# A change to a kernel

A Trainium2 kernel in raw Bass. Each change is traced through the code before it is run; then its result is given, and at the end why.

## The inputs

From the reference program:

~~~python
D_MODEL = 2048
BATCH = 1
SEQ = 256
DEPTH = 2
HEAD_DIM = 128
N_MIX_HEADS = D_MODEL // HEAD_DIM
N_ATTN_HEADS = 3 * N_MIX_HEADS // 4
N_SGU_GROUPS = N_MIX_HEADS - N_ATTN_HEADS
SGU_GROUP = HEAD_DIM
ATTN_WIDTH = N_ATTN_HEADS * HEAD_DIM
SGU_WIDTH = N_SGU_GROUPS * SGU_GROUP
MIX_IN = 3 * ATTN_WIDTH + 2 * SGU_WIDTH
CHUNK = 128
DILATED_BRANCHES = ((128, 1), (512, 4), (2048, 16))
BRANCH_BLOCK = 128
ROPE_THETA = 500000.0
ROPE_DIM = HEAD_DIM // 4
CONV_WIDTH = 3
D_FF = -(-8 * D_MODEL // (3 * 256)) * 256
N_EVEN = (DEPTH + 1) // 2
N_ODD = DEPTH // 2
EPS = 1e-6
kernel_name = "hybrid_dilated_attn_sgu_shortconv_adaln"
_drawn_inputs = setup_inputs
def setup_inputs(seed: int = 0) -> dict:
    key = jax.random.key(seed)
    ks = jax.random.split(key, 20)
    nrm = jax.random.normal
    f32 = jnp.float32
    d = D_MODEL
    x = nrm(ks[0], (BATCH, SEQ, d), f32)
    c = nrm(ks[1], (BATCH, d), f32)
    positions = (jnp.arange(SEQ, dtype=jnp.int32)[None, :]
                 + jax.random.randint(ks[2], (BATCH, 1), 0, 4096, dtype=jnp.int32))
    ada_w = nrm(ks[3], (DEPTH, d, 6 * d), f32) * (0.5 * d ** -0.5)
    ada_b = nrm(ks[4], (DEPTH, 6 * d), f32) * 0.02
    norm_mix = 1.0 + 0.02 * nrm(ks[5], (DEPTH, d), f32)
    norm_ffn = 1.0 + 0.02 * nrm(ks[6], (DEPTH, d), f32)
    ab_w_in = nrm(ks[7], (N_EVEN, d, MIX_IN), f32) * d ** -0.5
    sgu_w = nrm(ks[8], (N_EVEN, N_SGU_GROUPS, CHUNK, CHUNK), f32) * CHUNK ** -0.5
    sgu_b = 1.0 + 0.1 * nrm(ks[9], (N_EVEN, N_SGU_GROUPS, CHUNK), f32)
    ab_w_out = nrm(ks[10], (N_EVEN, ATTN_WIDTH + SGU_WIDTH, d), f32) * (ATTN_WIDTH + SGU_WIDTH) ** -0.5
    conv_w_in = nrm(ks[11], (N_ODD, d, 3 * d), f32) * d ** -0.5
    conv_w = nrm(ks[12], (N_ODD, CONV_WIDTH, d), f32) * CONV_WIDTH ** -0.5
    conv_w_out = nrm(ks[13], (N_ODD, d, d), f32) * d ** -0.5
    ffn_w_gate = nrm(ks[14], (DEPTH, d, D_FF), f32) * d ** -0.5
    ffn_w_up = nrm(ks[15], (DEPTH, d, D_FF), f32) * d ** -0.5
    ffn_w_down = nrm(ks[16], (DEPTH, D_FF, d), f32) * D_FF ** -0.5
    final_norm = 1.0 + 0.02 * nrm(ks[17], (d,), f32)
    return {"x": x, "c": c, "positions": positions, "ada_w": ada_w, "ada_b": ada_b,
            "norm_mix": norm_mix, "norm_ffn": norm_ffn, "ab_w_in": ab_w_in,
            "sgu_w": sgu_w, "sgu_b": sgu_b, "ab_w_out": ab_w_out,
            "conv_w_in": conv_w_in, "conv_w": conv_w, "conv_w_out": conv_w_out,
            "ffn_w_gate": ffn_w_gate, "ffn_w_up": ffn_w_up, "ffn_w_down": ffn_w_down,
            "final_norm": final_norm}
def setup_inputs(seed=0):
    import zlib
    import numpy as np
    out = dict(_drawn_inputs(seed))
    spreads = {}
    factors = {'norm_mix': 4.439, 'norm_ffn': 6.395, 'sgu_b': 4.6, 'final_norm': 2.832}
    for name, (base, spread) in spreads.items():
        noise = np.random.default_rng([zlib.crc32(name.encode()), seed]).standard_normal(out[name].shape)
        drawn = base * np.exp(spread * noise) if base else spread * noise
        out[name] = __import__('jax').numpy.asarray(drawn.astype(out[name].dtype))
    for name, factor in factors.items():
        out[name] = (out[name] * factor).astype(out[name].dtype)
    return out
~~~

## The kernel

This version passes the check below. Parts that the changes do not touch are left out, as marked.

~~~python
from contextlib import ExitStack
import numpy as np
import concourse.bass as bass
from concourse import mybir
F32 = mybir.dt.float32
F32R = mybir.dt.float32r
I32 = mybir.dt.int32
ALU = mybir.AluOpType
ACT = mybir.ActivationFunctionType
AX_X = mybir.AxisListType.X
P = 128
D = 2048
S = 256
KT = D // P
# ... lines 15 to 17 left out
COLS = 512
# ... lines 19 to 32 left out
HIGH = 6
ADA_SLOTS = 6
ADA_COLS = 1024
SH_M, SC_M, G_M, SH_F, SC_F, G_F = range(6)
U_IN, U_OUT, U_F0, U_CI, U_CO, U_F1, U_END = 0, 44, 60, 192, 240, 256, 388
PIECES = 2 * U_END
Q, K, V, SG_U, SG_V = (0, 1, 2), (3, 4, 5), (6, 7, 8), 9, 10
# ... lines 40 to 50 left out
KEPT = {c: n for n, c in enumerate((0, 3, 1, 4, 2, 5, 9, 10))}
# ... lines 52 to 69 left out
GROUP_END[G_CI], GROUP_END[G_F1] = U_CI + 6, U_F1 + 6
# ... lines 71 to 90 left out
ADA = ([(0, SH_M, q) for q in range(4)] + [(0, G_M, n) for n in range(2)]
       + [(0, SH_F, q) for q in range(4)] + [(0, G_F, n) for n in range(2)]
       + [(1, w, n) for w in (SC_M, SH_M, SC_F, G_M, SH_F, G_F) for n in range(2)])
QUARTERS = 4
QUARTER_OF = {j: (k, q) for k, w in ((0, SH_M), (1, SH_F)) for q in range(4) for j in (ADA.index((0, w, q)),)}
GATES = ((0, G_M), (0, G_F), (1, G_M), (1, G_F))
OPS = [(j, k) for j in range(len(ADA)) for k in range(KT)]
ANGLES_AT, TRIG_AT = 3, 5
REDUCE_AT = {9: 1, 17: 2, 25: 3}
def is_row(j):
    return ADA[j][1] in (G_M, G_F)
def halves(j):
    return 1 if j in QUARTER_OF else 2
def cols_done(layer, which, n):
    j = ADA.index((layer, which, n))
    return COLS_BEFORE[j, halves(j) - 1] + 1
def rows_done(layer, which, n):
    return ROWS_BEFORE[ADA.index((layer, which, n)), 1] + 1
def norm_mod(k, layer, which, q):
# ... lines 110 to 116 stand in the diff
            return a0 + (a1 - a0) * (max(u, u0) - u0) // (u1 - u0)
SCORE_UNIT = (32, 33, 34, 35, 36, 37, 39, 40, 41, 42, 43, 44)
U_SG = 45
SCORE_AT = {u: n for n, u in enumerate(SCORE_UNIT)}
QK_TURNS = ((30, 0, 0, 0), (31, 0, 1, 0), (32, 0, 0, 1), (33, 0, 1, 1), (34, 1, 0, 0), (35, 1, 1, 0),
            (36, 1, 0, 1), (37, 1, 1, 1), (38, 2, 0, 0), (39, 2, 1, 0), (40, 2, 0, 1), (41, 2, 1, 1))
QK_TURNS = tuple(sorted(QK_TURNS))
QK_AT = {u: [b for b, q in enumerate(QK_TURNS) if q[0] == u] for u in range(U_SG + 2)}
QK_INDEX = {q[1:]: b for b, q in enumerate(QK_TURNS)}
BOUNDARY = [u + d for u in (U_F0, U_CI, U_F1) for d in (-2, -1, 0, 1)]
ADA_REDUCE = {}
for j in range(QUARTERS, len(ADA)):
    u = next(u for u in range(U_END) if ada_to(u) > OPS.index((j, KT - 1))) + 2
    free = [v for v in range(u, U_END) if v - 4 not in SCORE_UNIT and v not in BOUNDARY and not (is_row(j) and v - 4 in BOUNDARY)]
    ADA_REDUCE[j] = tuple(free[:halves(j)])
F_TURNS = {max(ADA_REDUCE[j][0], U_F0 + q + 1): q for j, (k, q) in QUARTER_OF.items() if k and q}
ADA_AT = {u: [(j, n) for j, at in ADA_REDUCE.items() for n, v in enumerate(at) if v == u] for u in range(U_END)}
REDUCED = [(q, 0) for q in range(QUARTERS)] + [r for u in range(U_END) for r in ADA_AT[u]]
RED_INDEX = {r: n for n, r in enumerate(REDUCED)}
ROWS_BEFORE = {r: sum(is_row(j) for j, n in REDUCED[:i]) for i, r in enumerate(REDUCED)}
COLS_BEFORE = {r: i - ROWS_BEFORE[r] for i, r in enumerate(REDUCED)}
RES = ([(G_OUT + n, n, t, n == 3) for n in range(4) for t in range(2)]
       + [(gate_group(0, 5) + 2 + n, n, t, False) for n in range(4) for t in range(2)]
       + [(gate_group(0, 10) + 2 + n, n, t, n == 3) for n in range(4) for t in range(2)]
       + [(G_CO + n, n, t, n == 3) for n in range(4) for t in range(2)]
       + [(gate_group(1, 5) + 2 + n, n, t, False) for n in range(4) for t in range(2)]
       + [(gate_group(1, 10) + 2 + n, n, t, n == 3) for n in range(4) for t in range(2)])
RES_GATE = ((0, G_M), (0, G_F), (0, G_F), (1, G_M), (1, G_F), (1, G_F))
R_OUT, R_F0, R_CO, R_F1 = 0, 8, 24, 32
BY_VE = [sum(r[3] for r in RES[:i]) for i in range(len(RES) + 1)]
# ... lines 147 to 155 stand in the diff
    return sum(done), len(done) - sum(done)
def heads_by(u):
    return sum(v + 4 <= u for v in SCORE_UNIT)
def acc_bank(g, t):
    return 2 * (g % 2) + t
def mod_column(layer, which, n):
    return 6 * KT * layer + KT * which + n
def decoder_kernel(nc, x_in, c_col, pos, ada_w, ada_b, g_mix, g_ffn, w_in, sgu_w, sgu_b, w_out,
                   conv_in, conv_w, conv_out, ff_gate, ff_up, ff_down, g_fin, freq_in, ident_in,
                   mask_in, out):
    with ExitStack() as ctx:
        def sb(name, shape, dt=F32):
            return ctx.enter_context(nc.sbuf_tensor(name, shape, dt))
        def sems(names):
            return [ctx.enter_context(nc.semaphore(n)) for n in names.split()]
        ARENA = 68
        sb("arena", [P, ARENA * 256])
# ... lines 173 to 175 left out
        xns = [at("xn0", 52, [3, COLS])] + 4 * [at("xn", 0, [3, COLS])]
        hfs = [at("hf0", 58, [3, COLS])] + 4 * [at("hf", 6, [3, COLS])]
        kept = at("kept", 0, [len(KEPT), 2, COLS])
        mixed = at("mixed", 0, [KT, 2 * S], F32R)
# ... lines 180 to 200 left out
        h = sb("h", [P, KT, 2 * S], F32R)
        final = nc.alloc_sbuf_tensor_at("final", [P, 8, COLS], F32, offset=nc.sbuf_base - KT * 2 * S * 4)
# ... lines 203 to 213 left out
        mod = sb("mod", [P, 12 * KT])
        adab = sb("adab", [P, 12 * KT])
        gain = sb("gain", [P, 4, KT])
        gsc = sb("gsc", [P, KT])
        cact = sb("cact", [P, KT])
        cwt = sb("cwt", [P, 3, KT])
# ... lines 220 to 234 left out
        ps = ctx.enter_context(nc.psum_tensor("ps", [P, 8, COLS], F32))
        Q_BANK, S_BANK, P_BANK, O_BANK, ADA_BANK = 4, 5, 6, 7, 7
# ... lines 237 to 243 left out
        ada_step, ada_init, red_done, mod_done, row_done = sems("ada_step ada_init red_done mod_done row_done")
# ... lines 245 to 249 left out
        xn_ready, turned, hf_ready, hf_ve, h_hi, h_ready = sems("xn_ready turned hf_ready hf_ve h_hi h_ready")
        front_hi, front_ready = sems("front_hi front_ready")
        rope_step, rope_ready, qk_turned, qk_copied = sems("rope_step rope_ready qk_turned qk_copied")
        sc_done, sc_used, mx_done, nmx_ready, e_done, rden_done, p_ready = sems(
            "sc_done sc_used mx_done nmx_ready e_done rden_done p_ready")
        pt_done, pt_copied, o_done, o_hi, o_ready = sems("pt_done pt_copied o_done o_hi o_ready")
        seeded, cols_summed = sems("seeded cols_summed")
        gelu_ready, mix_done, gated_ready, sg_turned, sg_hi, sg_ready = sems(
            "gelu_ready mix_done gated_ready sg_turned sg_hi sg_ready")
        y_turned, tap0, tap1, conv_ready = sems("y_turned tap0 tap1 conv_ready")
        gb_turned, cv_ready, cv_hi, cv_done = sems("gb_turned cv_ready cv_hi cv_done")
        act_turned, act_hi, act_ready = sems("act_turned act_hi act_ready")
        gained, out_ready, out_act = sems("gained out_ready out_act")
        N_CONST = 10
        def consumed(engine, v):
            if v in CLOSING:
                engine.wait_ge(acc_done[1], CLOSING[v] + 1)
            else:
                engine.wait_ge(piece_used, USED_TO[v + 1])
        def summed(engine, a):
# ... lines 270 to 279 stand in the diff
            t, q = TURNS[k][i]
            return h[:, 4 * q + m0:4 * q + m1, S * low + P * t:S * low + P * t + P]
        def columns_of(v, j):
            layer, which, n = ADA[j]
            return v[:, :].rearrange("p (w f) -> p w f", f=KT)[:, which:which + 2, 4 * n:4 * n + 4]
        def half_columns(v, j, n):
            layer, which, q = ADA[j]
            col = mod_column(layer, which, 8 * q + 4 * n)
            return v[:, col:col + 4]
        def row_columns(j, n):
            first = ADA_COLS * ADA[j][2] + COLS * n
            return slice(first, first + COLS)
        def kept_of(c, t):
            return kept[:, KEPT[c], t, :] if c in KEPT else vtok[:, t, COLS * (c - 6):COLS * (c - 5)]
        def fkept_of(c, w):
            return fkept[:, 2 * (2 - c) + w] if c < 3 else fkept3[:, w]
        def whole(engine, c):
            for t in range(2):
                freed(engine, LAST[c], t)
        def freed(engine, g, t):
            engine.wait_ge(acc_free[acc_bank(g, t)], g // 2 + 1)
# ... lines 301 to 345 left out
        def _(sp):
# ... lines 347 to 368 left out
            for a in range(ADA_SLOTS, KT):
# ... lines 370 to 372 left out
            for u in range(U_END):
# ... lines 374 to 378 left out
                if u == U_F1 + 8:
# ... lines 380 to 389 left out
        def _(pool):
# ... lines 391 to 416 left out
            for u in range(U_F0):
# ... lines 418 to 428 left out
        def _(sa):
# ... lines 430 to 439 left out
            def row_high_part(u):
                for j, n in ADA_AT.get(u + 1, ()):
                    if is_row(j):
                        gate = GATES.index(ADA[j][:2])
# ... lines 444 to 446 left out
                        summed(sa, OPS.index((j, KT - 1)))
# ... lines 448 to 474 left out
                sa.wait_ge(ms_ready, 2 * k + t + 1)
                nc.scalar.activation(std[:, t:t + 1], ms[:, t:t + 1], ACT.Sqrt, bias=eps[:, 0:1], scale=1.0 / D)\
                    .then_inc(std_ready, 1)
            def norm_xn(k, i):
                t, q = TURNS[k][i]
                sa.wait_ge(rstd_ready, 2 * k + t + 1)
                if i >= 3:
                    sa.wait_ge(turned, 8 * k + i - 2)
                nc.scalar.activation(xns[k][:, i % 3, :], x[:, t, COLS * q:COLS * q + COLS], ACT.Identity,
                                     scale=rstd[:, t:t + 1]).then_inc(xn_ready, 1)
            def norm_scaled(k, i, layer, sh, blocks=range(4)):
                t, q = TURNS[k][i]
                sa.wait_ge(turned, 8 * k + i + 1)
                sa.wait_ge(gsc_ready, norm_gain(k, q))
                sa.wait_ge(mod_done, norm_mod(k, layer, sh, q))
                if 8 * k + i >= 3:
                    sa.wait_ge(h_ready, 8 * k + i - 2)
# ... lines 492 to 498 stand in the diff
                nc.scalar.activation(h_of(k, i, 0, 4, 0), hf_of(k, i, 0, 4), ACT.Copy).then_inc(h_hi, 1)
            def norm_front(k, i, layer, sh):
# ... lines 501 to 508 stand in the diff
                if m is not None:
                    sa.wait_ge(o_done, m + 1)
                    nc.scalar.activation(mixed[:, m, 0:S], ps[:, O_BANK, 0:S], ACT.Copy).then_inc(o_hi, 1)
            def norm_quarter(q):
                for i in (2 * q, 2 * q + 1):
                    if q:
                        norm_scaled(0, i, 0, SH_M)
                        norm_hi(0, i)
                    else:
                        norm_front(0, i, 0, SH_M)
                for i in (2 * q + 3, 2 * q + 4):
                    if i < 8:
                        norm_xn(0, i)
            def keep_visit(v, t):
                if v not in BEFORE or v in SEEDED:
                    evict(kept_of(VISITS[v][0], t), v, t)
                if v + 2 < G_OUT and v + 2 in SEEDED:
                    seed(kept_of(VISITS[v + 2][0], t), v + 2, t, BEFORE[v + 2])
            def norm(k, layer, sh, u):
                nc.scalar.activation(warm[:, k - 1:k], eps[:, 1:2], ACT.Sqrt)
                hi_next(u - 2, 0)
                hi_next(u - 2, 1)
                square(NORM_RES[k] + 6)
# ... lines 532 to 542 stand in the diff
                hi_next(u + 1, 0)
                hi_next(u + 1, 1)
                norm_later(k, layer, sh, 2)
            def norm_later(k, layer, sh, q):
                for i in (2 * q, 2 * q + 1):
                    if i + 2 < 8:
                        norm_xn(k, i + 2)
                    norm_scaled(k, i, layer, sh)
            def norm_first(u):
                nc.scalar.activation(warm[:, 0:1], eps[:, 1:2], ACT.Sqrt)
                hi_next(u - 2, 0)
                hi_next(u - 2, 1)
                square(NORM_RES[1] + 6)
# ... lines 556 to 566 stand in the diff
                for half in HALVES:
                    nd, nu = len(half), 8 * len(half)
                    silu_at, prod_at, turn_at = chunk_frames(f, half)
                    for n in range(nu + 4 * nd):
                        if u0 + (2 if f else 0) <= u + n < u0 + FEED_UNITS - 2:
                            hi_next(u + n, 0)
                            if n in silu_at:
                                c = silu_at[n]
                                for t in range(2):
                                    if c:
                                        freed(sa, gate_group(f, c - 1) + 1, t)
                                    evict(silu[:, t, :], gate_group(f, c), t, ACT.Silu)
                            if f == 0 and u == u0 and n < 8 * F_VISITED:
                                for t in range(2):
                                    if n < 6 * F_VISITED:
                                        k, c, w = F_UNITS[n]
                                        evict(fkept_of(c, w)[:, t, :], G_F0 + n, t)
                                    if 2 * F_VISITED <= n + 2 < 8 * F_VISITED:
# ... lines 585 to 587 left out
                            if f and u + n == u0 + 3:
                                norm_later(3, 1, SH_F, 3)
                            if u + n in F_TURNS:
                                q = F_TURNS[u + n]
                                for i in (2 * q, 2 * q + 1):
                                    norm_scaled(1, i, 0, SH_F)
                                for i in (2 * q + 3, 2 * q + 4):
                                    if i < 8:
                                        norm_xn(1, i)
# ... lines 597 to 625 left out
            for i in range(3):
                norm_xn(0, i)
# ... lines 628 to 632 left out
            for n in range(U_SG + 2):
                v = VISIT_AT.get(n)
                hi_next(n, 0)
                for t in range(2):
                    if v is not None:
# ... lines 638 to 651 left out
                if m is not None:
                    sa.wait_ge(rden_done, m + 1)
                    for q, (a, b) in enumerate(((0, P), (P, 3 * P))):
                        nc.scalar.activation(prob[:, m % 2, a:b], prob[:, m % 2, a:b], ACT.Identity,
# ... lines 656 to 664 left out
                if m is not None:
# ... lines 666 to 671 left out
                if m is not None:
# ... lines 673 to 693 left out
            norm_first(U_F0)
            feed(0, U_F0)
            norm(2, 1, SH_M, U_CI)
            for n in range(2, 51):
                u, g = U_CI + n, G_CI + n // 4
# ... lines 699 to 711 left out
                if n == 3:
                    norm_later(2, 1, SH_M, 3)
                if i < 4 and step in (9, 10):
# ... lines 715 to 718 left out
                    for m in range(2):
                        k = 2 * b + m
                        nc.scalar.activation(taps[:, k % 4, :], ps[:, 4 + b % 2, S * m:S * m + S], ACT.Identity,
# ... lines 722 to 736 left out
            norm(3, 1, SH_F, U_F1)
            feed(1, U_F1)
# ... lines 739 to 743 left out
            for n in range(2):
                sa.wait_ge(gained, 3 + n + 1)
                nc.scalar.activation(final[:, 4 + n, :], final[:, 4 + n, :], ACT.Identity, scale=rstd[:, 1:2]).then_inc(out_act, 1)
        @block.vector
        def _(ve):
# ... lines 749 to 757 left out
            def ada_op(a):
# ... lines 759 to 773 left out
                else:
                    if k:
                        ve.wait_ge(ada_step, KT * j + k)
                    nc.vector.scalar_tensor_tensor(out=to, in0=src, scalar=c, in1=to, op0=ALU.mult, op1=ALU.add)\
                        .then_inc(ada_step, 1)
            def ada_ops(u):
                for a in range(ada_to(u - 1), ada_to(u)):
                    ada_op(a)
# ... lines 782 to 824 left out
                ve.wait_ge(std_ready, 2 * k + t + 1)
                nc.vector.reciprocal(rstd[:, t:t + 1], std[:, t:t + 1]).then_inc(rstd_ready, 1)
            def low_part(k, i, m0, m1):
                nc.vector.tensor_tensor(h_of(k, i, m0, m1, 1), hf_of(k, i, m0, m1), h_of(k, i, m0, m1, 0).bitcast(F32),
                                        ALU.subtract).then_inc(front_ready if m1 == 2 else h_ready, 1)
            def norm_lo(k, i):
                if k:
                    scaled(ve, k, i)
                    nc.vector.tensor_copy(h_of(k, i, 0, 4, 0), hf_of(k, i, 0, 4)).then_inc(h_hi, 1)
                ve.wait_ge(h_hi, 8 * k + i + 1)
                low_part(k, i, 0, 4)
            def norm_scaled(k, i, layer, sh, blocks):
                t, q = TURNS[k][i]
                ve.wait_ge(turned, 8 * k + i + 1)
                ve.wait_ge(gsc_ready, norm_gain(k, q))
                ve.wait_ge(mod_done, norm_mod(k, layer, sh, q))
                for m in blocks:
# ... lines 842 to 848 stand in the diff
                    norm_scaled(k, i, layer, sh, range(2))
                    scaled(ve, k, i, 2)
# ... lines 851 to 860 stand in the diff
                scale_gain(layer, sh + 1, 0, of)
                scale_gain(layer, sh + 1, 1, of)
                lo_next(u - 2, 0)
                residual(NORM_RES[k] + 6)
                mean(k, 0)
                inverse(k, 0)
                lo_next(u - 2, 1)
                norm_front(k, 0, layer, sh)
                residual(NORM_RES[k] + 7)
                lo_next(u - 1, 0)
                mean(k, 1)
                inverse(k, 1)
                lo_next(u - 1, 1)
                norm_front(k, 1, layer, sh)
                lo_next(u, 0)
# ... lines 876 to 886 stand in the diff
            def residual(r):
                g, n, t, on_ve = RES[r]
                layer, which = RES_GATE[r // 8]
                ve.wait_ge(acc_done[t], g + 1)
                ve.wait_ge(row_done, rows_done(layer, which, n // 2))
                if r >= 2 and RES[r - 2][3]:
                    ve.wait_ge(x_ve, BY_VE[r - 1])
                elif r >= 2:
                    ve.wait_ge(x_pool, BY_POOL[r - 1])
                nc.vector.tensor_tensor(tmp[:, r % 2, :], ps[:, acc_bank(g, t), :], grow[:, COLS * n:COLS * n + COLS],
                                        ALU.mult).then_inc(acc_free[acc_bank(g, t)], 1)
                if on_ve:
                    freed(ve, g, t)
                    ve.wait_ge(x_pool, BY_POOL[r])
                    xs = x[:, t, COLS * n:COLS * n + COLS]
                    nc.vector.tensor_tensor(xs, xs, tmp[:, r % 2, :], ALU.add).then_inc(x_ve, 1)
            def norm_first(u):
                lo_next(u - 2, 0)
                residual(NORM_RES[1] + 6)
                mean(1, 0)
                inverse(1, 0)
                lo_next(u - 2, 1)
                norm_front(1, 0, 0, SH_F)
                residual(NORM_RES[1] + 7)
                lo_next(u - 1, 0)
                mean(1, 1)
# ... lines 913 to 920 stand in the diff
                    nd, nu = len(half), 8 * len(half)
                    silu_at, prod_at, turn_at = chunk_frames(f, half)
                    for n in range(nu + 4 * nd):
                        if u0 + (2 if f else 0) <= u + n < u0 + FEED_UNITS - 2:
                            lo_next(u + n, 0)
                            if n in prod_at:
                                c = prod_at[n]
                                g = gate_group(f, c) + 1
                                for t in range(2):
                                    e = 2 * (CHUNKS * f + c) + t
                                    freed(ve, g - 1, t)
                                    if e >= 2:
                                        ve.wait_ge(act_turned, e - 1)
                                    ve.wait_ge(acc_done[t], g + 1)
                                    nc.vector.tensor_tensor(prod[:, t, :], ps[:, acc_bank(g, t), :], silu[:, t, :],
                                                            ALU.mult).then_inc(acc_free[acc_bank(g, t)], 1)
                            if n >= nu and (n - nu) % nd == nd - 1:
                                r = (R_F0, R_F1)[f] + (8 if half[0] else 0) + 2 * ((n - nu) // nd)
# ... lines 939 to 946 stand in the diff
                                    k = 4 * (c - half[0])
                                    ve.wait_ge(act_hi, 2 * (CHUNKS * f + c) + t + 1)
                                    nc.vector.tensor_tensor(act[:, k:k + 4, S + P * t:S + P * t + P],
                                                            ps[:, 4 + t, :].rearrange("p (m t) -> p m t", m=4),
                                                            act[:, k:k + 4, P * t:P * t + P].bitcast(F32), ALU.subtract)\
                                        .then_inc(act_ready, 1)
                            keep_mod(u + n)
                            ada_ops(u + n)
                            if u + n in F_TURNS:
                                norm_lo(1, 2 * F_TURNS[u + n])
                                norm_lo(1, 2 * F_TURNS[u + n] + 1)
                    u += nu + 4 * nd
            def head_lo(n):
                m = SCORE_AT.get(n - 4)
                if m is not None:
                    ve.wait_ge(o_hi, m + 1)
                    nc.vector.tensor_tensor(mixed[:, m, S:2 * S], ps[:, O_BANK, 0:S], mixed[:, m, 0:S].bitcast(F32),
# ... lines 964 to 970 left out
            def angle(n, ins):
                ins.then_inc(ang_step, 1)
# ... lines 973 to 988 left out
            for a in range(KT):
# ... lines 990 to 1004 left out
            for n in range(U_SG + 2):
                m = SCORE_AT.get(n - 1)
                if m is not None:
# ... lines 1008 to 1010 left out
                if m is not None:
# ... lines 1012 to 1048 left out
                ada_ops(n)
# ... lines 1050 to 1052 left out
            for n in range(U_SG + 2 - U_OUT, 14):
# ... lines 1054 to 1057 left out
                        residual(R_OUT + 2 * m + 1)
                lo_next(U_OUT + n, 1)
                head_lo(U_OUT + n)
                keep_mod(U_OUT + n)
                ada_ops(U_OUT + n)
            norm_first(U_F0)
            feed(0, U_F0)
            norm(2, 1, SH_M, 1, U_CI)
            for n in range(2, 51):
                u, g = U_CI + n, G_CI + n // 4
                i, step = n // 12, n % 12
                lo_next(u, 0)
                if i < 4 and step == 7:
                    for t in range(2):
                        ve.wait_ge(acc_done[t], g + 1)
                        freed(ve, g - 1, t)
                        if i:
                            ve.wait_ge(y_turned, 2 * i)
# ... lines 1076 to 1083 stand in the diff
                        for m in range(2):
                            k = 2 * b + m
                            if d == 1:
                                ve.wait_ge(tap0, 2 * b + 2)
                            else:
                                ve.wait_ge(tap1, k + 1)
                            nc.vector.scalar_tensor_tensor(
                                out=taps[:, k % 4, d:S], in0=ps[:, 4 + b % 2, S * m:S * m + S - d],
                                scalar=cwt[:, 2 - d, k:k + 1], in1=taps[:, k % 4, d:S], op0=ALU.mult, op1=ALU.add)\
                                .then_inc((tap1, conv_ready)[d - 1], 1)
                if i and step == 1:
                    for p in range(2):
                        b = 2 * (i - 1) + p
                        ve.wait_ge(gb_turned, b + 1)
                        ve.wait_ge(conv_ready, 2 * b + 2)
                        nc.vector.tensor_tensor(convd[:, 2 * p:2 * p + 2, :],
                                                ps[:, 6 - 2 * p, :].rearrange("p (m t) -> p m t", m=2),
# ... lines 1101 to 1108 left out
                ada_ops(u)
            for n in range(3, 14):
# ... lines 1111 to 1116 left out
                ada_ops(U_CO + n)
            norm(3, 1, SH_F, 3, U_F1)
            feed(1, U_F1)
# ... lines 1120 to 1148 left out
        def _(pe):
            def half_unit(u, g, t, first, last, of, k0, half):
# ... lines 1151 to 1155 left out
                for k in range(2):
# ... lines 1157 to 1162 left out
                    ins = nc.tensor.matmul(to, low, whi[v % HIGH][:, k, :], start=False, stop=end, skip_group_check=on)
                if last and half == 1:
                    ins.then_inc(acc_done[t], 1)
                elif t == 1:
                    ins.then_inc(piece_used, 1)
            def begin(g, t):
                if g in SEEDED:
                    pe.wait_ge(seeded, 2 * SEEDED.index(g) + t + 1)
                elif g >= 2:
                    freed(pe, g - 2, t)
            def unit(u, g, n, nu, of, ready=None, value=None, k0=None):
                by_tokens = ((0, 0), (1, 0), (0, 1), (1, 1))
                by_pieces = ((0, 0), (0, 1), (1, 0), (1, 1))
                for half, t in by_tokens if n == nu - 1 else by_pieces:
                        if n == 0 and half == 0:
                            begin(g, t)
                        if ready is front_ready:
                            pe.wait_ge((h_ready if half else front_ready), value(t))
                        elif ready is not None and half == 0:
                            pe.wait_ge(ready, value(t))
                        half_unit(u, g, t, n == 0 and g not in SEEDED, n == nu - 1, of, 4 * n if k0 is None else k0, half)
            def tokens_unit(u, g, t, n, nu, of, k0=None, between=None, front=None):
                if n == 0:
                    begin(g, t)
                for half in range(2):
                    if front is not None:
                        pe.wait_ge((front_ready, h_ready)[half], (2 * front + t, 8 * front + t)[half] + 1)
                    half_unit(u, g, t, n == 0, n == nu - 1, of, 4 * n if k0 is None else k0, half)
                    if half == 0 and between is not None:
# ... lines 1192 to 1196 left out
            def ready_sums(j, n):
                summed(pe, OPS.index((j, KT - 1)))
# ... lines 1199 to 1203 left out
            def reduce_cols(j):
                pe.wait_ge(ones_ready, 1)
                sums = ready_sums(j, 0)
                for n in range(8):
                    ins = nc.tensor.matmul(ps[:, ADA_BANK, COLS - 8 + n:COLS - 7 + n], sums[:, P * n:P * n + P],
                                           ones_r[:, 0:1].bitcast(F32), start=True, stop=True)
                ins.then_inc(red_done, 1)
            def turn_cols(j, n):
                sums = ready_sums(j, n)
                for m in range(4):
                    col = COLS * n + P * m
                    ins = turn(ps[:, ADA_BANK, P * m:P * m + P], sums[:, col:col + P])
                ins.then_inc(red_done, 1)
# ... lines 1217 to 1222 left out
                                 start=False, stop=True).then_inc(red_done, 1)
            def idle_work(n):
                pe.wait_ge(ones_ready, 1)
                for _ in range(n):
                    nc.tensor.matmul(ps[:, acc_bank(1, 1), :].rearrange("p (m q) -> p m q", m=4), ones_r[:, :],
                                     ones_r[:, :].unsqueeze(1).to_broadcast([P, 4, P]), start=True, stop=True)
            def reduce_ada(u):
                for j, n in ADA_AT[u]:
                    if heads_by(u):
                        pe.wait_ge(o_ready, min(HEADS, heads_by(u)))
                    if is_row(j):
                        reduce_row(j, n)
                    elif j in QUARTER_OF:
                        reduce_cols(j)
                    else:
                        turn_cols(j, n)
            def turn(to, src):
# ... lines 1240 to 1250 stand in the diff
                tokens_unit(u + 1, g + 1, 0, 0, 4, h, None, (k, 1))
                tokens_unit(u, g, 1, 0, 4, h, None, (k, 2), k)
                tokens_unit(u + 1, g + 1, 1, 0, 4, h, None, (k, 3))
                for n in range(2, 8):
                    q = n // 2
                    if n in (2, 4):
                        norm_turn(k, n + 2)
                        norm_turn(k, n + 3)
                    unit(u + n, g + n % 2, q, 4, h, None if n % 2 else h_ready, lambda t: 8 * k + 2 * q + t + 1)
                    reduce_ada(u + n)
            def feed(f, u0):
                u = u0
                for half in HALVES:
                    nd, nu = len(half), 8 * len(half)
                    silu_at, prod_at, turn_at = chunk_frames(f, half)
                    for n in range(nu + 4 * nd):
                        if f == 0 and u == u0 and n < 8 * F_VISITED:
                            k, c, w = F_UNITS[n]
                            if n == 0:
                                tokens_unit(u0, G_F0, 0, 0, 1, h, front=1)
                                tokens_unit(u0 + 1, G_F0 + 1, 0, 0, 1, h, None, (1, 1))
                                tokens_unit(u0, G_F0, 1, 0, 1, h, front=1)
                                tokens_unit(u0 + 1, G_F0 + 1, 1, 0, 1, h)
                            elif n > 1:
                                unit(u0 + n, G_F0 + n, 0, 1, h, h_ready, lambda t: 8 + 2 * k + t + 1, 4 * k)
                        elif u + n >= u0 + 8:
# ... lines 1277 to 1289 left out
                        if f == 0 or u + n >= u0 + 8:
# ... lines 1291 to 1293 left out
                            if n in turn_at:
                                c = turn_at[n]
                                for t in range(2):
# ... lines 1297 to 1300 left out
                                    for m in range(4):
                                        ins = turn(ps[:, 4 + t, P * m:P * m + P], prod[:, t, P * m:P * m + P])
                                    ins.then_inc(act_turned, 1)
                            reduce_ada(u + n)
                    u += nu + 4 * nd
            def out_unit(n):
# ... lines 1307 to 1312 left out
                unit(U_OUT + n, G_OUT + m, ks.index(k), 4, mixed, ready, lambda t: value, 4 * k)
            def heads_out(n):
                m = SCORE_AT.get(n - 4)
                if m is not None:
# ... lines 1317 to 1330 left out
            for k in range(7, 11):
                summed(pe, OPS.index((0, k)))
                idle_work(3)
            norm_turn(0, 0)
            for k in range(12, 15):
                summed(pe, OPS.index((0, k)))
# ... lines 1337 to 1340 left out
            for n in range(U_SG + 2):
                if n < 44:
                    v, c, k = IN_UNITS[n]
                    ks = VISITS[v][1]
                    unit(n, v, ks.index(k), len(ks), h, (h_ready if k else front_ready) if n == FIRST_OF[k] else None,
# ... lines 1346 to 1352 left out
                for b in QK_AT[n]:
# ... lines 1354 to 1359 left out
                    for m in range(2):
                        for t in range(2):
                            col = P * (2 * p + m)
                            ins = turn(ps[:, Q_BANK, S * m + P * t:S * m + P * t + P], kept[:, KEPT[(Q, K)[kind][i]], t, col:col + P])
                    ins.then_inc(qk_turned, 1)
                m = SCORE_AT.get(n)
                if m is not None:
# ... lines 1367 to 1374 left out
                if m is not None:
# ... lines 1376 to 1378 left out
                    for q in range(3):
                        ins = turn(ps[:, P_BANK, P * q:P * q + P], prob[:, m % 2, P * q:P * q + P])
                    ins.then_inc(pt_done, 1)
                heads_out(n)
                if n == U_SG:
# ... lines 1384 to 1387 left out
                    for t in range(2):
                        for g in range(GROUPS):
                            cols = slice(P * g, P * g + P)
                            ins = nc.tensor.matmul(ps[:, S_BANK - t, cols], wst[:, g, :], kept[:, KEPT[SG_V], t, cols],
                                                   start=True, stop=True)
                        ins.then_inc(mix_done, 1)
                if n == U_SG + 1:
                    pe.wait_ge(gated_ready, 2 * GROUPS)
                    for p in range(2):
                        for m in range(2):
                            for t in range(2):
                                col = P * (2 * p + m)
                                ins = turn(ps[:, S_BANK - p, S * m + P * t:S * m + P * t + P], gated[:, t, col:col + P])
                        ins.then_inc(sg_turned, 1)
# ... lines 1402 to 1407 left out
            feed(0, U_F0)
            norm_units(2, U_CI, G_CI)
            for n in range(8, 50):
                u = U_CI + n
# ... lines 1412 to 1416 left out
                if i < 4 and step in (9, 10):
# ... lines 1418 to 1424 left out
                    for m in range(2):
                        for t in range(2):
                            col = P * (2 * p + m)
                            ins = turn(ps[:, 4 + p, S * m + P * t:S * m + P * t + P], yt[:, t, col:col + P])
                    ins.then_inc(y_turned, 1)
                if i and step == 1:
                    freed(pe, G_CI + 3 * i - 1, 0)
                    freed(pe, G_CI + 3 * i - 1, 1)
                    for p in range(2):
# ... lines 1434 to 1438 left out
                        for m in range(2):
                            for t in range(2):
                                col = P * (2 * p + m)
                                ins = turn(ps[:, 6 - 2 * p, S * m + P * t:S * m + P * t + P], gb[:, t, col:col + P])
                        ins.then_inc(gb_turned, 1)
# ... lines 1444 to 1451 left out
            norm_units(3, U_F1, G_F1)
            feed(1, U_F1)
# ... lines 1454 to 1498 left out
~~~

## The check

Each version is built for the chip and then run in the instruction-level simulator with its race detector on. The run must end, and the outputs must be finite and agree with the reference within bounds. A version can fail by a data race, a semaphore race, a deadlock, NaN or inf, wrong values, a read of memory that it has not written, or a refusal by the build. The simulator fills memory that was never written with NaN and refuses most reads of bytes that still belong to an earlier tile.

## Change 1, to the kernel above

~~~diff
--- before.py
+++ after.py
@@ -110,7 +110,7 @@
     return cols_done(layer, which, q // 2 if k > 1 else q)
 def norm_gain(k, q):
     return 8 + 2 * (k - 2) + q // 2 + 1 if k > 1 else 4 * k + q + 1
-ADA_PACE = ((-1, KT), (8, 32), (16, 48), (24, 64), (33, 80), (42, 93), (50, 108), (U_F0 - 1, 124), (U_F0 + 19, 160), (U_F0 + 42, 192), (U_F1 + 14, 384), (U_END, 384))
+ADA_PACE = ((-1, KT), (8, 32), (16, 48), (24, 64), (33, 80), (42, 93), (50, 108), (U_F0 - 1, 124), (U_F0 + 19, 160), (U_F0 + 42, 192), (U_CI - 3, 284), (U_CI + 3, 286), (U_F1 - 3, 362), (U_F1 + 3, 364), (U_F1 + 24, 384), (U_END, 384))
 def ada_to(u):
     for (u0, a0), (u1, a1) in zip(ADA_PACE, ADA_PACE[1:]):
         if u <= u1:
@@ -147,9 +147,21 @@
 BY_POOL = [i - BY_VE[i] for i in range(len(RES) + 1)]
 NORM_RES = (None, R_OUT, R_F0 + 8, R_CO, R_F1 + 8)
 NORM_OF = {r: k for k in range(1, 5) for r in range(NORM_RES[k], NORM_RES[k] + 8)}
-SCALED_VE = [(k, i) for k in (1, 2, 3) for i in (0, 1)]
-SCALED_SA = [(k, i) for k in range(4) for i in range(8) if (k, i) not in SCALED_VE]
-TURN_BANKS = ((4, 5, 6), (4, 5, 6), (4, 5, 6), (4, 5, 6))
+SHARED = [(k, i) for k in (1, 2, 3) for i in (0, 1)]
+BY_SA = {}
+for _k in range(4):
+    for _i in range(8):
+        BY_SA[_k, _i] = max(BY_SA.values(), default=0) + (2 if (_k, _i) in SHARED else 4)
+def turn_bank(k, i, m):
+    if k == 0:
+        return 4 + i % 3
+    if i < 2:
+        return ((4, 4, 5, 5), (6, 6, 4, 4))[i][m]
+    return (5, 6, 4)[(i - 2) % 3]
+def turned_before(k, i):
+    if k == 0:
+        return i - 3 if i >= 3 else None
+    return (None, None, 0, 1, 1, 2, 3, 4)[i]
 TURNS = 5 * [[(t, q) for q in range(4) for t in range(2)]]
 def reduced_by(u):
     done = [is_row(j) for v in range(u + 1) for j, n in ADA_AT[v]]
@@ -270,10 +282,12 @@
             j, k = OPS[a]
             engine.wait_ge(ada_step, KT * j + k + 1)
         def scaled(engine, k, i, blocks=4):
-            if (k, i) in SCALED_VE:
-                engine.wait_ge(hf_ve, 4 * SCALED_VE.index((k, i)) + blocks)
+            if (k, i) in SHARED:
+                engine.wait_ge(hf_ve, 2 * SHARED.index((k, i)) + 2)
+                if blocks == 4:
+                    engine.wait_ge(hf_ready, BY_SA[k, i])
             else:
-                engine.wait_ge(hf_ready, 4 * SCALED_SA.index((k, i)) + blocks)
+                engine.wait_ge(hf_ready, BY_SA[k, i] - 4 + blocks)
         def hf_of(k, i, m0, m1):
             return hfs[k][:, i % 3, P * m0:P * m1].rearrange("p (m t) -> p m t", m=m1 - m0)
         def h_of(k, i, m0, m1, low):
@@ -492,7 +506,7 @@
                 for m in blocks:
                     f = 4 * q + m
                     col = mod_column(layer, sh, f)
-                    nc.scalar.activation(hfs[k][:, i % 3, P * m:P * m + P], ps[:, TURN_BANKS[k][i % len(TURN_BANKS[k])], P * m:P * m + P], ACT.Identity,
+                    nc.scalar.activation(hfs[k][:, i % 3, P * m:P * m + P], ps[:, turn_bank(k, i, m), P * m:P * m + P], ACT.Identity,
                                          bias=mod[:, col:col + 1], scale=gsc[:, f:f + 1]).then_inc(hf_ready, 1)
             def norm_hi(k, i):
                 scaled(sa, k, i)
@@ -501,8 +515,13 @@
                 norm_scaled(k, i, layer, sh, range(2))
                 scaled(sa, k, i, 2)
                 nc.scalar.activation(h_of(k, i, 0, 2, 0), hf_of(k, i, 0, 2), ACT.Copy).then_inc(front_hi, 1)
+                norm_back(k, i, layer, sh)
+            def norm_back(k, i, layer, sh):
                 norm_scaled(k, i, layer, sh, range(2, 4))
-                scaled(sa, k, i)
+                if k:
+                    sa.wait_ge(hf_ready, BY_SA[k, i])
+                else:
+                    scaled(sa, k, i)
                 nc.scalar.activation(h_of(k, i, 2, 4, 0), hf_of(k, i, 2, 4), ACT.Copy).then_inc(h_hi, 1)
             def head_hi(n):
                 m = SCORE_AT.get(n - 4)
@@ -532,11 +551,14 @@
                 norm_std(k, 0)
                 norm_xn(k, 0)
                 hi_next(u - 1, 0)
+                norm_back(k, 0, layer, sh)
                 hi_next(u - 1, 1)
                 square(NORM_RES[k] + 7)
                 norm_std(k, 1)
-                for i in range(1, 4):
-                    norm_xn(k, i)
+                norm_xn(k, 1)
+                norm_xn(k, 2)
+                norm_back(k, 1, layer, sh)
+                norm_xn(k, 3)
                 hi_next(u, 0)
                 hi_next(u, 1)
                 norm_later(k, layer, sh, 1)
@@ -556,11 +578,14 @@
                 norm_std(1, 0)
                 norm_xn(1, 0)
                 hi_next(u - 1, 0)
+                norm_back(1, 0, 0, SH_F)
                 hi_next(u - 1, 1)
                 square(NORM_RES[1] + 7)
                 norm_std(1, 1)
                 norm_xn(1, 1)
-                for i in range(2, 5):
+                norm_xn(1, 2)
+                norm_back(1, 1, 0, SH_F)
+                for i in range(3, 5):
                     norm_xn(1, i)
             def feed(f, u0):
                 u = u0
@@ -842,7 +867,7 @@
                     f = 4 * q + m
                     col = mod_column(layer, sh, f)
                     nc.vector.tensor_scalar(hfs[k][:, i % 3, P * m:P * m + P],
-                                            ps[:, TURN_BANKS[k][i % len(TURN_BANKS[k])], P * m:P * m + P],
+                                            ps[:, turn_bank(k, i, m), P * m:P * m + P],
                                             gsc[:, f:f + 1], mod[:, col:col + 1], ALU.mult, ALU.add).then_inc(hf_ve, 1)
             def norm_front(k, i, layer, sh):
                 if k:
@@ -851,10 +876,6 @@
                     nc.vector.tensor_copy(h_of(k, i, 0, 2, 0), hf_of(k, i, 0, 2)).then_inc(front_hi, 1)
                 ve.wait_ge(front_hi, 2 * k + i + 1)
                 low_part(k, i, 0, 2)
-                if k:
-                    norm_scaled(k, i, layer, sh, range(2, 4))
-                    scaled(ve, k, i)
-                    nc.vector.tensor_copy(h_of(k, i, 2, 4, 0), hf_of(k, i, 2, 4)).then_inc(h_hi, 1)
                 ve.wait_ge(h_hi, 8 * k + i + 1)
                 low_part(k, i, 2, 4)
             def norm(k, layer, sh, of, u):
@@ -876,11 +897,11 @@
                 lo_next(u, 1)
                 norm_lo(k, 2)
                 norm_lo(k, 3)
-                for d in (-2, -1, 0):
-                    ada_ops(u + d)
                 lo_next(u + 1, 0)
                 lo_next(u + 1, 1)
-                ada_ops(u + 1)
+                norm_later(k, 2)
+                for d in (-2, -1, 0, 1):
+                    ada_ops(u + d)
             def norm_later(k, q):
                 norm_lo(k, 2 * q)
                 norm_lo(k, 2 * q + 1)
@@ -913,8 +934,6 @@
                 inverse(1, 1)
                 lo_next(u - 1, 1)
                 norm_front(1, 1, 0, SH_F)
-                ada_ops(u - 2)
-                ada_ops(u - 1)
             def feed(f, u0):
                 u = u0
                 for half in HALVES:
@@ -939,8 +958,11 @@
                                 residual(r)
                                 residual(r + 1)
                             lo_next(u + n, 1)
-                            if f and u + n in (u0 + 2, u0 + 4):
-                                norm_later(3, (u + n - u0) // 2 + 1)
+                            if f and u + n == u0 + 4:
+                                norm_later(3, 3)
+                            if f == 0 and u + n == u0:
+                                ada_ops(u0 - 2)
+                                ada_ops(u0 - 1)
                             if n in turn_at:
                                 c = turn_at[n]
                                 for t in range(2):
@@ -1076,8 +1098,8 @@
                         nc.vector.tensor_tensor(yt[:, t, :], ps[:, acc_bank(g, t), :], gc[:, t, :], ALU.mult)\
                             .then_inc(acc_free[acc_bank(g, t)], 1)
                 lo_next(u, 1)
-                if n in (2, 4):
-                    norm_later(2, n // 2 + 1)
+                if n == 4:
+                    norm_later(2, 3)
                 if i < 4 and step in (9, 10):
                     b = 2 * i + step - 9
                     for d in (1, 2):
@@ -1240,11 +1262,10 @@
                 return nc.tensor.transpose(to, src, ident[:, :])
             def norm_turn(k, i):
                 pe.wait_ge(xn_ready, 8 * k + i + 1)
-                banks = TURN_BANKS[k]
-                if i >= len(banks):
-                    scaled(pe, k, i - len(banks))
+                if turned_before(k, i) is not None:
+                    scaled(pe, k, turned_before(k, i))
                 for m in range(4):
-                    ins = turn(ps[:, banks[i % len(banks)], P * m:P * m + P], xns[k][:, i % 3, P * m:P * m + P])
+                    ins = turn(ps[:, turn_bank(k, i, m), P * m:P * m + P], xns[k][:, i % 3, P * m:P * m + P])
                 ins.then_inc(turned, 1)
             def norm_units(k, u, g):
                 tokens_unit(u, g, 0, 0, 4, h, front=k)
~~~

### Trace

1. Hunks in order.
- `ADA_PACE`: new knots at U_CI-3/+3 and U_F1-3/+3, end at U_F1+24. This moves `ADA_REDUCE`.
- `SHARED`, `BY_SA`, `turn_bank`, `turned_before` replace `SCALED_*` and `TURN_BANKS` (PSUM banks 4-6, `hf_ready`, `hf_ve`).
- `scaled`: new thresholds.
- SA: `norm_scaled` bank; `norm_front` split off `norm_back`; `norm_back` calls in `norm` and `norm_first` (`hf`, `h`, `h_hi`).
- VE: bank; blocks 2,3 removed from `norm_front`; `ada_ops` deferred; `norm_later(k, 2)` moved into `norm`; feed and conv calls trimmed.
- PE: `norm_turn` waits and banks.

2. Counts. `BY_SA` for k=0 is 4,8,...,32. For k=1 it is 34,36,40,...,60; for k=2, 62,64,68,...,88; for k=3, 90,92,96,...,116. SA increments `hf_ready` 4 times per k=0 turn, twice for shared turns (blocks 2,3), then 4 times for i>=2, in that order, so the sums match. `hf_ve` gets 2 per shared turn, giving 2,4,...,12, which equals `2 * SHARED.index + 2`. For k=0, `BY_SA - 4 + blocks` with i=1, blocks=2 is 6, as before.

3. Banks for k>=1. (k,0) uses banks 4,4,5,5; (k,1) uses 6,6,4,4; i=2..7 use 5,6,4,5,6,4. PE waits `scaled` of turn 0,1,1,2,3,4.
- (k,2) in bank 5 follows SA's read of (k,0).
- (k,3) in bank 6 follows VE's read of (k,1).
- (k,4) in bank 4 follows SA's read of (k,1).
- (k,5), (k,6), (k,7) follow turns 2, 3, 4, which had banks 5, 6, 4. Each reuse is guarded.

4. Suspicion: (k,1) writes bank 4 columns 256-511 with `turned_before` None, while VE reads (k,0) from bank 4 columns 0-255. The Trainium skill's PSUM page says any same bank and quadrant overlap of two engines is a collision, so disjoint columns do not help. VE's `norm_front(k, 0)` runs `scaled(ve, k, i, 2)`, a wait on its own `hf_ve`, hence its reads are complete. Only later does VE issue `inverse(k, 1)`, whose `rstd_ready` 2k+2 is awaited by SA's `norm_xn(k, 1)`, whose `xn_ready` 8k+2 is awaited by PE. The chain orders the write after the read.

5. Simultaneous readers: VE takes bank 4 and SA bank 5 for (k,0); VE bank 6 and SA bank 4 for (k,1). While SA reads bank 5 for (k,0), PE cannot yet write 6 and 4 for (k,1), since SA issues `norm_xn(k, 1)` only after `norm_back(k, 0)`. No pair meets.

6. Earlier tenants: (k,0) now touches bank 5 sooner. Before k=1 that bank held SGU turns, before k=2 `act` turns (4+t), before k=3 taps. Each result feeds the projection whose `acc_done` gates `residual(NORM_RES[k] + 6)`, and so rstd and xn. The SGU copy-out and its waits are partly left out, but the last projection consumes that data. After a norm, the last turns now lie 7 in bank 4, 5 in 5, 6 in 6; PE's units wait `h_ready` through 8k+8, which follows all those reads.

7. Handoff of blocks 2,3. SA writes `hf`, waits `hf_ready` for `BY_SA[k, i]`, copies to `h` and increments `h_hi`. VE waits `h_hi` 8k+i+1 before `low_part(k, i, 2, 4)`. Both `hf` and `h` are complete then. Blocks 0,1 still go through `hf_ve` and `front_hi`.

8. Does `h_hi` now have two incrementing engines that mix? For k=1, SA supplies 9 and 10, VE 11..16. SA's 10 needs `turned` 10, which needs rstd from VE after VE passed the wait on 9. VE's 11 comes after its wait on 10. SA's 17 follows `rstd_ready` for k=2, later on VE than its own 16. Every wait has a single possible source.

9. SA overwriting old bytes. For (2,0), `h_ready` is awaited at only 14, while slot 0 last held (1,6), read by the 15th low part. Before feed's remaining units PE waited `h_ready` 16, and SA waits `turned` 17 from PE. That also covers `h` readers and the arena's `mixed` and `prod` readers, since the skill's PSUM page has matmuls complete in program order. Silu's reader VE is covered by its `acc_free`, which PE awaits.

10. Deadlock, first turn. VE `norm_front(k, 0)` now waits on SA past `hi_next(u - 1, 0)`. Its body is left out; taken as a two-unit lead over six `whi` slots, it needs PE to have consumed a piece of unit u-2. Those weights were made before the norm, and the units do not need the new `h`. VE already did `lo_next(u - 2, 1)`. No cycle on the printed lines.

11. Second turn. SA holds `norm_back(k, 1)` on `turned` 8k+2 before `hi_next(u, 0)`. PE reaches it after unit u, token 0 (`front_ready` 2k+1, `h_ready` 8k+1) and the first part of unit u+1; its high and low come from `hi_next(u - 1, ...)` and `lo_next(u - 1, ...)`, both ahead. `norm_xn(k, 2)` precedes the hold and (k,3) follows; PE's turn (k,2) needs only xn 8k+3 and `scaled(k,0)`. PE's (k,3) needs (k,1), which SA finishes first.

12. `norm_later(k, 2)` in VE's `norm` waits `hf_ready` for turns 4,5. SA makes them in its own `norm_later(k, layer, sh, 2)` at the end of `norm`. PE turns 4,5 at n=2, before `unit(u + 2)`. SA's `norm_scaled(k, 5)` wants `h_ready` 8k+3, supplied by VE `norm_lo(k, 2)` earlier. It proceeds. Turns 6,7 remain at n=4 and u0+4, each once; no turn is duplicated or lost.

13. Ada order. VE: loop through 57, then 58 and 59 in feed's first trip before `ada_ops(60)`; in `norm`, u-2..u+1 and then n=2. Ascending, once each. `ada_to` at U_CI-3 is 284 and at U_CI+1 is 285, so one op is deferred; at U_F0 four are (120-123), within 6 slots.

14. Pace deadlines. Job 15 needs 256 ops, reached near u=163, before U_CI=192. Job 17 reaches 288 at 197 and reduces at 199, 200. Job 18 reduces from 211, after the layer-0 residuals. Job 21 reaches 352 at 246 and reduces at 248, 249, before norm 3 at 254. Jobs 22 and 23 reduce from 266 and 282, while the first layer-1 FFN residual comes after 48 gate/up units. All rows and columns arrive in time.

15. SP's order of weight and ada loads is left out. Its block on a deferred ada slot could hold up weights needed by the `lo_next` that now comes earlier; the shift is only one unit's pair, and the prefetch depth is not printed.

16. Weighing: no printed line gives a certain fault. The riskiest access is the (k,1) write into bank 4, closed by `ve.wait_ge(hf_ve, ...)` before `inverse(k, 1)` and then `rstd_ready` and `xn_ready`. The residual risk is a deadlock through SP's unseen ordering. A pass is forecast.

Verdict before the run: it passes the check (chance of passing: 82 in 100).

### Result

The version passed the check.

## Why change 1 passed

A near version failed with a data race:

~~~text
PsumBankConflict: PSUM bank conflict (core 0): Activation READ(ps) and the earlier DVE READ(ps) both use PSUM bank 4, partitions 0-31, and nothing orders them: the earlier instruction is DVE instruction #383 and engine Activation is only synchronized with DVE instructions through #381.
[cut]
~~~

From that version to this one:

~~~diff
--- before.py
+++ after.py
@@ -153,5 +153,14 @@
     for _i in range(8):
         BY_SA[_k, _i] = max(BY_SA.values(), default=0) + (2 if (_k, _i) in SHARED else 4)
-TURN_BANKS = ((4, 5, 6), (4, 5, 6), (4, 5, 6), (4, 5, 6))
+def turn_bank(k, i, m):
+    if k == 0:
+        return 4 + i % 3
+    if i < 2:
+        return ((4, 4, 5, 5), (6, 6, 4, 4))[i][m]
+    return (5, 6, 4)[(i - 2) % 3]
+def turned_before(k, i):
+    if k == 0:
+        return i - 3 if i >= 3 else None
+    return (None, None, 0, 1, 1, 2, 3, 4)[i]
 TURNS = 5 * [[(t, q) for q in range(4) for t in range(2)]]
 def reduced_by(u):
@@ -498,5 +507,5 @@
                     f = 4 * q + m
                     col = mod_column(layer, sh, f)
-                    nc.scalar.activation(hfs[k][:, i % 3, P * m:P * m + P], ps[:, TURN_BANKS[k][i % len(TURN_BANKS[k])], P * m:P * m + P], ACT.Identity,
+                    nc.scalar.activation(hfs[k][:, i % 3, P * m:P * m + P], ps[:, turn_bank(k, i, m), P * m:P * m + P], ACT.Identity,
                                          bias=mod[:, col:col + 1], scale=gsc[:, f:f + 1]).then_inc(hf_ready, 1)
             def norm_hi(k, i):
@@ -859,5 +868,5 @@
                     col = mod_column(layer, sh, f)
                     nc.vector.tensor_scalar(hfs[k][:, i % 3, P * m:P * m + P],
-                                            ps[:, TURN_BANKS[k][i % len(TURN_BANKS[k])], P * m:P * m + P],
+                                            ps[:, turn_bank(k, i, m), P * m:P * m + P],
                                             gsc[:, f:f + 1], mod[:, col:col + 1], ALU.mult, ALU.add).then_inc(hf_ve, 1)
             def norm_front(k, i, layer, sh):
@@ -1254,9 +1263,8 @@
             def norm_turn(k, i):
                 pe.wait_ge(xn_ready, 8 * k + i + 1)
-                banks = TURN_BANKS[k]
-                if i >= len(banks):
-                    scaled(pe, k, i - len(banks))
+                if turned_before(k, i) is not None:
+                    scaled(pe, k, turned_before(k, i))
                 for m in range(4):
-                    ins = turn(ps[:, banks[i % len(banks)], P * m:P * m + P], xns[k][:, i % 3, P * m:P * m + P])
+                    ins = turn(ps[:, turn_bank(k, i, m), P * m:P * m + P], xns[k][:, i % 3, P * m:P * m + P])
                 ins.then_inc(turned, 1)
             def norm_units(k, u, g):
~~~

The change splits each turn in `SHARED` between two engines. VE scales blocks 0 and 1 in `norm_front`, and SA scales blocks 2 and 3 in `norm_back`. Both wait for the same `turned` value and neither waits for the other's reads of that turn, so they may read PSUM together.

In the near version both read `TURN_BANKS[k][i % len(TURN_BANKS[k])]`, which is bank 4 for turn (k,0). The message reports an Activation read against DVE instruction #383 on bank 4, with Activation synchronized only through #381. The lines that differ change the banks and PE's waits in `norm_turn`, and the reads of bank 4 that they part are those of a turn (k,0): SA's block 2 or 3 against VE's block 0 or 1. The message does not name the block. Disjoint columns do not help. The message states the conflict by bank and partitions, and the Trainium skill's PSUM page says two different engines must not use one bank and quadrant at once, reads included.

The line that prevents it is `return ((4, 4, 5, 5), (6, 6, 4, 4))[i][m]`. VE gets bank 4 and SA bank 5 for i = 0; VE gets 6 and SA 4 for i = 1.

Bank 4 passes from VE to PE and then SA in order. VE's `scaled(ve, k, i, 2)` precedes `inverse(k, 1)`, whose `rstd_ready` leads to `xn_ready` and then `turned`. Later reuse waits through `turned_before`: turns 2 to 7 wait for 0, 1, 1, 2, 3, 4.

The trace in hindsight. The forecast was right. Step 5 decided it: VE reads bank 4 while SA reads 5, then 6 against 4, exactly the separation the near version lacked. Step 4 closed the bank 4 handoff. Recounted: `BY_SA` ends at 32, 60, 88 and 116; `hf_ve` ends at 12; ops 120 to 123 are deferred at `U_F0` and one at `U_CI`; job 17 reduces at 199 and 200, job 21 at 248 and 249. Step 16 called the (k,1) write the riskiest access, while the near run failed on the two engines' reads. Step 10 assumed the left-out body of `hi_next`, and step 15 left SP's order open; the pass settles the deadlock doubt for the simulator only. Behaviour on a chip is not run.

To carry over. When the blocks of one PSUM tile are split between ScalarE and VectorE behind the same wait, check that the two shares lie in different banks (or quadrants), since disjoint columns do not separate even two reads. Then check each new bank's reuse against both engines' completion counts.
